# A change to a kernel

A Trainium2 kernel in Tile. Each change is traced through the code before it is run; then its result is given, and at the end why.

## The inputs

From the reference program:

~~~python
D_MODEL = 1024
BATCH = 1
SEQ = 2048
DEPTH = 1
MIX_WIDTH = D_MODEL
S5_WIDTH = D_MODEL // 4
S5_GROUP_DIM = 16
S5_GROUPS = S5_WIDTH // S5_GROUP_DIM
S5_STATE = 64
SSD_INNER = MIX_WIDTH - S5_WIDTH
SSD_HEAD_DIM = 64
SSD_HEADS = SSD_INNER // SSD_HEAD_DIM
SSD_GROUPS = 4
SSD_HPG = SSD_HEADS // SSD_GROUPS
SSD_STATE = 128
SSD_CONV = 4
SSD_CHUNK = 128
SSD_CONV_DIM = SSD_INNER + 2 * SSD_GROUPS * SSD_STATE
IN_COLS = S5_WIDTH + SSD_INNER + SSD_CONV_DIM + SSD_HEADS
MEM_LEN = 256
XA_HEADS = 4
XA_HEAD_DIM = D_MODEL // XA_HEADS
D_FF = 256 * ((8 * D_MODEL // 3 + 255) // 256)
FFN_CONV = 3
NORM_EPS = 1e-6
kernel_name = "hybrid_s5_ssd_xattn_convffn"
~~~

The reference program's inputs, by name, type and shape:

~~~text
x: float32 [1, 2048, 1024]
mem: float32 [1, 256, 1024]
mix_norm_w: float32 [1, 1024]
w_in: float32 [1, 1024, 2828]
s5_lambda_re: float32 [1, 16, 64]
s5_lambda_im: float32 [1, 16, 64]
s5_log_dt: float32 [1, 16]
s5_b_re: float32 [1, 16, 64, 16]
s5_b_im: float32 [1, 16, 64, 16]
s5_c_re: float32 [1, 16, 16, 64]
s5_c_im: float32 [1, 16, 16, 64]
s5_d: float32 [1, 256]
s5_w_glu: float32 [1, 256, 256]
ssd_conv_w: float32 [1, 4, 1792]
ssd_conv_b: float32 [1, 1792]
ssd_dt_bias: float32 [1, 12]
ssd_a_log: float32 [1, 12]
ssd_d: float32 [1, 12]
ssd_norm_w: float32 [1, 768]
w_out: float32 [1, 1024, 1024]
xa_norm_w: float32 [1, 1024]
mem_norm_w: float32 [1, 1024]
xa_wq: float32 [1, 1024, 1024]
xa_wk: float32 [1, 1024, 1024]
xa_wv: float32 [1, 1024, 1024]
xa_wo: float32 [1, 1024, 1024]
ffn_norm_w: float32 [1, 1024]
ffn_w_up: float32 [1, 1024, 5632]
ffn_conv_w: float32 [1, 3, 2816]
ffn_conv_b: float32 [1, 2816]
ffn_w_down: float32 [1, 2816, 1024]
final_norm_w: float32 [1024]
~~~

## The kernel

This version passes the check below. Parts that the changes do not touch are left out, as marked.

~~~python
from contextlib import ExitStack
import numpy as np
import concourse.bass as bass
import concourse.tile as tile
from concourse import mybir
from concourse.masks import make_identity
F32 = mybir.dt.float32
F32R = mybir.dt.float32r
I32 = mybir.dt.int32
AF = mybir.ActivationFunctionType
ALU = mybir.AluOpType
AX = mybir.AxisListType
P = 128
LOG2E = 1.4426950408889634
ROUND = 12582912.0
def flat(a):
    return a.rearrange("p a b -> p (a b)")
def bcol(a, n):
    return a.rearrange("p (a b) -> p a b", b=1).to_broadcast([a.shape[0], a.shape[1], n])
class Kit:
    def __init__(self, tc, cx, n_t, n_raw):
        self.tc, self.nc = tc, tc.nc
        self.V, self.S, self.G, self.TE = tc.nc.vector, tc.nc.scalar, tc.nc.gpsimd, tc.nc.tensor
        ep = cx.enter_context
        self.cp = ep(tc.tile_pool(name="const", bufs=1))
        self.dp = ep(tc.tile_pool(name="dram", bufs=1, space=bass.MemoryType.DRAM))
        self.rp = ep(tc.tile_pool(name="raw", bufs=n_raw))
        self.tp = ep(tc.tile_pool(name="t", bufs=n_t))
        self.pp = ep(tc.tile_pool(name="ps", bufs=8, space=bass.MemoryType.PSUM))
        self.sm = ep(tc.tile_pool(name="small", bufs=4))
        self.fg, self.bg = [], []
        nc = self.nc
        self.ident = self.cp.tile([P, P], F32, name="ident")
        make_identity(nc, self.ident)
        self.m05 = self.cp.tile([P, 1], F32, name="m05")
        nc.vector.memset(self.m05, -0.5)
    def raw(self, n=1024):
        return self.rp.tile([P, n], F32, tag="raw", name="raw")
    def t(self, dt=F32, n=512, p=P):
        return self.tp.tile([p, n], dt, tag="t", name="t")
    def ps(self):
        return self.pp.tile([P, 512], F32, tag="ps", name="ps")
    def step(self, n=1, m=1):
        for lst, k in ((self.fg, n), (self.bg, m)):
            for _ in range(k):
                while lst:
                    try:
                        next(lst[0])
                        break
                    except StopIteration:
                        lst.pop(0)
    def drain(self, bg=False):
        lst = self.bg if bg else self.fg
        while lst:
            try:
                next(lst[0])
            except StopIteration:
                lst.pop(0)
    def halves(self, src, hi, lo):
        self.S.activation(hi, src, AF.Copy)
        self.V.tensor_tensor(lo, src, hi.bitcast(F32), op=ALU.subtract)
    def split(self, src, n=512):
        hi, lo = self.t(F32R, n), self.t(F32R, n)
        self.halves(src, hi, lo)
        return hi, lo
    def split2(self, raw):
        return [self.split(raw[:, 0:512]), self.split(raw[:, 512:1024])]
    def load(self, src):
        raw = self.raw()
        self.nc.sync.dma_start(out=raw, in_=src)
        return raw
    def load2(self, src):
        return self.split2(self.load(src))
    def mm3(self, out, terms, first=True, last=True):
        n = len(terms)
        for i, (lh, ll, rh, rl) in enumerate(terms):
            self.TE.matmul(out, lh, rh, start=first and i == 0, stop=False)
            self.TE.matmul(out, lh, rl, start=False, stop=False)
            self.TE.matmul(out, ll, rh, start=False, stop=last and i == n - 1)
    def rstd(self, out, ss, scale, eps):
        n = out.shape[1]
        self.V.tensor_scalar(out, ss, scale, eps, op0=ALU.mult, op1=ALU.add)
        self.G.tensor_tensor(out, out, self.m05[:, 0:1].to_broadcast([P, n]), op=ALU.pow)
    def norm(self, x, xs, w):
        ss = self.sm.tile([P, 1], F32, tag="ss", name="ss")
        self.S.activation(xs, x, AF.Square, accum_out=ss)
        self.rstd(ss, ss, 1.0 / 1024, 1e-6)
        self.V.scalar_tensor_tensor(xs, x, ss[:, 0:1], w, op0=ALU.mult, op1=ALU.mult)
    def tr4(self, src, hf):
        p = self.ps()
        for q in range(4):
            c = (hf * 4 + q) * 128
            self.TE.transpose(p[:, q * 128:q * 128 + 128], src[:, c:c + 128], self.ident)
        return p
    def exp(self, pool, x, n, tag):
        V = self.V
        def t(nm, dt=F32):
            return pool.tile([P, n], dt, tag=f"{tag}{nm}", name=f"{tag}{nm}")
        r, kf, p, ki = t("r"), t("k"), t("p"), t("i", I32)
        V.tensor_scalar(r, x, -87.0, 88.0, op0=ALU.max, op1=ALU.min)
        V.tensor_scalar(kf, r, LOG2E, ROUND, op0=ALU.mult, op1=ALU.add)
        V.tensor_scalar(kf, kf, ROUND, None, op0=ALU.subtract)
# ... lines 103 to 105 left out
        V.tensor_tensor(p, p, r, op=ALU.mult)
        for c in (1 / 120., 1 / 24., 1 / 6., 0.5, 1.0):
            V.scalar_tensor_tensor(p, p, c, r, op0=ALU.add, op1=ALU.mult)
        V.tensor_scalar(kf, kf, 127.0, None, op0=ALU.add)
        V.tensor_copy(ki, kf)
        V.tensor_scalar(ki, ki, 23, None, op0=ALU.logical_shift_left)
        V.scalar_tensor_tensor(p, p, 1.0, ki.bitcast(F32), op0=ALU.add, op1=ALU.mult)
        return p
class MixerIn:
    def __init__(self, k, cx, a, dram, T):
        self.k, self.a, self.d, self.T, self.NB = k, a, dram, T, T // 512
        nc, tc, V, G = k.nc, k.tc, k.V, k.G
        ep = cx.enter_context
        def pool(nm, bufs):
# ... lines 120 to 125 stand in the diff
        self.cw = c([P, 14, 5], "cw")
        nc.sync.dma_start(out=self.cw, in_=a["ssd_cw"])
        V.tensor_scalar(self.cw, self.cw, 0.5, None, op0=ALU.mult)
        self.dtb = c([12, 1], "dtb")
        nc.sync.dma_start(out=self.dtb, in_=a["ssd_dtb"])
        self.D, self.nw = c([P, 6], "D"), c([P, 6], "nw")
        nc.sync.dma_start(out=self.D, in_=a["ssd_D"])
        nc.sync.dma_start(out=self.nw, in_=a["ssd_nw"])
        V.tensor_scalar(self.nw, self.nw, 0.5, None, op0=ALU.mult)
        al = c([P, 12], "al")
        G.dma_start(out=al, in_=a["ssd_alog"].partition_broadcast(P))
        self.na = c([P, 12], "na")
        V.tensor_scalar(self.na, k.exp(self.sp, al, 12, "ea"), -1.0, None, op0=ALU.mult)
        self.one = c([P, 1], "one")
        V.memset(self.one, 1.0)
        self.tri = c([P, P], "tri")
        V.memset(self.tri, 1.0)
        G.affine_select(out=self.tri, in_=self.tri, pattern=[[1, P]], compare_op=ALU.is_ge, fill=0.0, base=0, channel_multiplier=-1)
# ... lines 144 to 151 left out
        G.affine_select(out=self.last, in_=self.last, pattern=[[0, P]], compare_op=ALU.is_ge, fill=0.0, base=-127, channel_multiplier=1)
# ... lines 153 to 162 left out
        k.halves(wdr, self.wdh, self.wdl)
# ... lines 164 to 166 left out
        for q in self.pk:
            V.memset(q, 0.0)
        self.prev = [self.u() for i in range(2)]
        for q in self.prev:
            V.memset(q, 0.0)
    def u(self, n=384, dt=F32):
# ... lines 173 to 179 stand in the diff
    def norm1_direct(self):
        k = self.k
        hs = [(k.t(F32R), k.t(F32R)) for _ in range(8)]
        for t in range(4):
            xs = self.norm1(t)
            for hf in range(2):
                p = k.tr4(xs, hf)
                for q in range(4):
                    h, l = hs[hf * 4 + q]
                    s, pq = slice(t * 128, t * 128 + 128), p[:, q * 128:q * 128 + 128]
                    k.halves(pq, h[:, s], l[:, s])
        return hs
    def norm1_rest(self):
        k = self.k
        for t in range(4, self.T // 128):
            xs = self.norm1(t)
            yield
            yield
            ht = k.raw()
            for hf in range(2):
                k.S.activation(ht[:, hf * 512:hf * 512 + 512], k.tr4(xs, hf), AF.Copy)
# ... lines 201 to 211 stand in the diff
        self.fetch()
        p = k.ps()
        for part in range(2):
            h, l = w[part]
            k.mm3(p, [(h[:, q * 128:q * 128 + 128], l[:, q * 128:q * 128 + 128], *hs[part * 4 + q]) for q in range(4)], first=part == 0, last=part == 1)
            k.step()
        return p
    def fetch(self):
        if self.order:
            self.ahead.append(self.k.load2(self.a["w_in"][self.order.pop(0)]))
# ... lines 222 to 233 left out
        k.V.scalar_tensor_tensor(xc, th, 1.0, xc, op0=ALU.add, op1=ALU.mult)
        return xc
    def zgate(self, p, i):
# ... lines 237 to 239 left out
        z = self.zp.tile([P, 512], F32, tag=f"z{i}", name="z")
        k.V.scalar_tensor_tensor(z, th, 1.0, p, op0=ALU.add, op1=ALU.mult)
        return z
    def dtprep(self, hs, b):
        k, V, S, TE = self.k, self.k.V, self.k.S, self.k.TE
        p = k.ps()
        k.mm3(p[0:12, :], [(self.wdh[:, q * 12:q * 12 + 12], self.wdl[:, q * 12:q * 12 + 12], *hs[q]) for q in range(8)])
# ... lines 247 to 249 left out
        pt = k.ps()
        for c in range(4):
            TE.transpose(pt[:, c * 12:c * 12 + 12], df[:, c * 128:c * 128 + 128], k.ident[0:12, 0:12])
# ... lines 253 to 258 left out
        V.tensor_scalar(s, e, 2.0, None, op0=ALU.add)
        V.reciprocal(s, s)
        V.tensor_tensor(s, s, e, op=ALU.mult)
        V.tensor_tensor(s2, s, s, op=ALU.mult)
        V.tensor_scalar(q, s2, 1 / 15., 1 / 13., op0=ALU.mult, op1=ALU.add)
        V.tensor_tensor(q, q, s2, op=ALU.mult)
        for c in (1 / 11., 1 / 9., 1 / 7., 1 / 5., 1 / 3.):
            V.scalar_tensor_tensor(q, q, c, s2, op0=ALU.add, op1=ALU.mult)
        V.scalar_tensor_tensor(q, q, 1.0, s, op0=ALU.add, op1=ALU.mult)
        V.tensor_scalar(v, v, 0.0, None, op0=ALU.max)
        dt, da, acs, hr, nacs, E, cd = sm("dt"), sm("da"), sm("acs"), sm("hr", F32R), sm("nacs"), sm("E"), sm("cd")
        V.scalar_tensor_tensor(dt, q, 2.0, v, op0=ALU.mult, op1=ALU.add)
# ... lines 271 to 276 stand in the diff
        pk = self.pk[b % 2]
        V.tensor_copy(hr, acs)
        V.tensor_copy(pk[:, :, 0:12], r4(hr.bitcast(F32)))
        V.tensor_tensor(pk[:, :, 32:44], r4(acs), r4(hr.bitcast(F32)), op=ALU.subtract)
        yield
        pr = k.ps()
        for c in range(4):
            TE.transpose(pr[0:44, c * 128:c * 128 + 128], pk[:, c, :], k.ident)
        rows = k.t(F32R, p=44)
        S.activation(rows, pr[0:44, :], AF.Copy)
        V.tensor_scalar(nacs, acs, -1.0, None, op0=ALU.mult)
        S.activation(E, acs, AF.Exp)
        pc = k.ps()
        TE.matmul(pc[:, 0:48], self.last, acs, start=True, stop=True)
# ... lines 291 to 293 left out
    def ssd(self, b, pr, dd, xs, Bs, Cs, zs, sqacc):
        k, V, S, G, TE = self.k, self.k.V, self.k.S, self.k.G, self.k.TE
        r6 = lambda a: a.rearrange("p (a b) -> p a b", b=64)
        v6 = lambda a, c: bcol(a[:, c * 12 + pr * 6:c * 12 + pr * 6 + 6], 64)
        L = self.lp.tile([P, 4, 6, P], F32, tag="L", name="L")
        for hh in range(6):
            h = pr * 6 + hh
            p = k.ps()
            TE.matmul(p, self.sel[h], dd["rows"], start=True, stop=False)
# ... lines 303 to 309 stand in the diff
            cs = slice(c * 128, c * 128 + 128)
            px = k.ps()
            for i in range(3):
                TE.transpose(px[:, i * 128:i * 128 + 128], xs[i][:, cs], k.ident)
            xdt, xdd = self.u(), self.u()
            V.tensor_tensor(r6(xdt), r6(px[:, 0:384]), v6(dd["dt"], c), op=ALU.mult)
            V.tensor_tensor(r6(xdd), r6(xdt), L[:, c, :, 127:128].to_broadcast([P, 6, 64]), op=ALU.mult)
            pB = k.ps()
            for i in range(2):
                TE.transpose(pB[:, i * 128:i * 128 + 128], Bs[i][:, cs], k.ident)
            Bt = self.u(256)
            S.activation(Bt, pB[:, 0:256], AF.Copy)
            st[c] = [xdt, xdd, Bt]
        def stage_cb(c):
            cs = slice(c * 128, c * 128 + 128)
            pc = k.ps()
            for i in range(2):
                TE.matmul(pc[:, i * 128:i * 128 + 128], Bs[i][:, cs], Cs[i][:, cs], start=True, stop=True)
            M = [self.u() for _ in range(2)]
            for i in range(2):
                m3 = M[i].rearrange("p (h l) -> p h l", h=3)
                V.tensor_tensor(m3, L[:, c, i * 3:i * 3 + 3, :], pc[:, i * 128:i * 128 + 128].rearrange("p (h l) -> p h l", h=1).to_broadcast([P, 3, P]), op=ALU.mult)
            st[c].append(M)
        def stage_y(c):
            cs = slice(c * 128, c * 128 + 128)
            xdt, xdd, Bt, M = st[c]
            po = k.ps()
            for i in range(2):
                o = slice(i * 192, i * 192 + 192)
                TE.matmul(po[:, o], Cs[i][:, cs], self.prev[pr][:, o], start=True, stop=True)
            yo = self.u()
            V.tensor_tensor(r6(yo), r6(po[:, 0:384]), v6(dd["E"], c), op=ALU.mult)
            pS = k.ps()
            for i in range(2):
                o = slice(i * 192, i * 192 + 192)
                TE.matmul(pS[:, o], Bt[:, i * 128:i * 128 + 128], xdd[:, o], start=True, stop=True)
            np_ = self.u()
            V.tensor_tensor(r6(np_), r6(self.prev[pr]), v6(dd["cd"], c), op=ALU.mult)
            V.tensor_tensor(np_, pS[:, 0:384], np_, op=ALU.add)
            self.prev[pr] = np_
            pd = k.ps()
            for h in range(6):
                o = slice(h * 64, h * 64 + 64)
                TE.matmul(pd[:, o], M[h // 3][:, (h % 3) * 128:(h % 3) * 128 + 128], xdt[:, o], start=True, stop=True)
            V.tensor_tensor(yo, pd[:, 0:384], yo, op=ALU.add)
            st[c] = yo
        def stage_out(c):
            cs = slice(c * 128, c * 128 + 128)
            yo = st.pop(c)
            py = k.ps()
            for i in range(3):
                TE.transpose(py[:, i * 128:i * 128 + 128], yo[:, i * 128:i * 128 + 128], k.ident)
            for i in range(3):
                j = pr * 3 + i
                V.scalar_tensor_tensor(gt[i][:, cs], xs[i][:, cs], self.D[:, j:j + 1], py[:, i * 128:i * 128 + 128], op0=ALU.mult, op1=ALU.add)
                V.tensor_tensor(gt[i][:, cs], gt[i][:, cs], zs[j][:, cs], op=ALU.mult)
# ... lines 366 to 380 left out
        for i in range(3):
            j = pr * 3 + i
            if pr == 0 and i == 0:
                S.activation(sqacc, gt[i], AF.Square)
            else:
                sq = k.t()
                S.activation(sq, gt[i], AF.Square)
# ... lines 388 to 402 stand in the diff
        for pr in range(2):
            one += [2 + pr * 3 + i for i in range(3)] + [8 + pr * 3 + i for i in range(3)]
            for i in range(2):
                one += [14 + pr * 2 + i, 18 + pr * 2 + i]
        self.order, self.ahead = one * self.NB, []
        hs = self.norm1_direct()
        self.fetch()
        self.fetch()
# ... lines 411 to 418 stand in the diff
            for i in range(2):
                p = self.proj(hs, i)
                ut = k.t()
                k.S.activation(ut, p, AF.Copy)
                k.nc.scalar.dma_start(out=self.d["u"][i][:, b * 512:b * 512 + 512], in_=ut)
                next(dtp, None)
            for pr in range(2):
                if b == self.NB - 1 and pr == 1:
                    k.bg.append(last)
                for i in range(3):
                    zs[pr * 3 + i] = self.zgate(self.proj(hs, 2 + pr * 3 + i), pr * 3 + i)
                    next(dtp, None)
                xs = [self.conv(self.proj(hs, 8 + pr * 3 + i), pr * 3 + i) for i in range(3)]
# ... lines 432 to 437 stand in the diff
def s5_setup(k, a, d, up, NJ):
    nc, V, G, TE, S = k.nc, k.V, k.G, k.TE, k.S
    sp = d["s5p"]
    sm = lambda nm, dt=F32: sp.tile([P, 16], dt, tag="5" + nm, name=nm)
    def b16(x, n=16):
        return bcol(x, n)
# ... lines 444 to 446 left out
    G.dma_start(out=ld, in_=a["s5_ldt"].partition_broadcast(P))
# ... lines 448 to 454 left out
    x1, ph, kf = sm("x1"), sm("ph"), sm("kf")
    V.tensor_tensor(x1, lr, dt, op=ALU.mult)
    mag = k.exp(sp, x1, 16, "e2")
    V.tensor_tensor(ph, li, dt, op=ALU.mult)
    yield
    V.tensor_scalar(kf, ph, 0.6366197723675814, ROUND, op0=ALU.mult, op1=ALU.add)
    V.tensor_scalar(kf, kf, ROUND, None, op0=ALU.subtract)
# ... lines 462 to 465 left out
    V.tensor_scalar(k0, ki, 1, None, op0=ALU.bitwise_and)
    V.tensor_scalar(k1, ki, 2, None, op0=ALU.bitwise_and)
# ... lines 468 to 473 left out
    V.tensor_tensor(z, ph, ph, op=ALU.mult)
    V.tensor_scalar(s0, z, -1.9515295891e-4, 8.3321608736e-3, op0=ALU.mult, op1=ALU.add)
    V.tensor_tensor(s0, s0, z, op=ALU.mult)
    V.scalar_tensor_tensor(s0, s0, -1.6666654611e-1, z, op0=ALU.add, op1=ALU.mult)
    V.scalar_tensor_tensor(s0, s0, 1.0, ph, op0=ALU.add, op1=ALU.mult)
    V.tensor_scalar(c0, z, 2.443315711809948e-5, -1.388731625493765e-3, op0=ALU.mult, op1=ALU.add)
    V.tensor_tensor(c0, c0, z, op=ALU.mult)
    V.scalar_tensor_tensor(c0, c0, 4.166664568298827e-2, z, op0=ALU.add, op1=ALU.mult)
    V.scalar_tensor_tensor(c0, c0, -0.5, z, op0=ALU.add, op1=ALU.mult)
    V.tensor_scalar(c0, c0, 1.0, None, op0=ALU.add)
    sn, cs = sm("sn"), sm("cs")
    for out, p0, q0, op in ((sn, s0, c0, ALU.add), (cs, c0, s0, ALU.subtract)):
        V.tensor_tensor(out, p0, even, op=ALU.mult)
        V.tensor_tensor(t1, q0, odd, op=ALU.mult)
        V.tensor_tensor(out, out, t1, op=op)
        V.tensor_tensor(out, out, sg, op=ALU.mult)
# ... lines 490 to 493 left out
    V.tensor_tensor(Xr[:, :, 1], mag, cs, op=ALU.mult)
# ... lines 495 to 500 left out
        V.tensor_tensor(xr, br, ar, op=ALU.mult)
        V.tensor_tensor(t, bi, ai, op=ALU.mult)
        V.tensor_tensor(xr, xr, t, op=ALU.subtract)
        V.tensor_tensor(xi, br, ai, op=ALU.mult)
        V.tensor_tensor(t, bi, ar, op=ALU.mult)
        V.tensor_tensor(xi, xi, t, op=ALU.add)
# ... lines 507 to 514 left out
    V.tensor_tensor(den, lr, lr, op=ALU.mult)
    V.tensor_tensor(t1, li, li, op=ALU.mult)
    V.tensor_tensor(den, den, t1, op=ALU.add)
    V.reciprocal(den, den)
    ar, ai = Xr[:, :, 1], Xi[:, :, 1]
    V.tensor_scalar(a1, ar, 1.0, None, op0=ALU.subtract)
# ... lines 521 to 523 left out
        V.tensor_tensor(out, out, t1, op=op)
        V.tensor_tensor(out, out, den, op=ALU.mult)
    big = lambda nm: sp.tile([P, 16, 16], F32, tag="5" + nm, name=nm)
    b1, b2, Ca, Cb, Ba, Bb = (big(n) for n in ("b1", "b2", "Ca", "Cb", "Ba", "Bb"))
    t2 = up(256).rearrange("p (a b) -> p a b", a=16)
# ... lines 529 to 534 left out
    for out, p0, q0, op in ((Ba, b1, b2, ALU.add), (Bb, b2, b1, ALU.subtract)):
        V.tensor_tensor(out, p0, b16(fr), op=ALU.mult)
        V.tensor_tensor(t2, q0, b16(fi), op=ALU.mult)
        V.tensor_tensor(out, out, t2, op=op)
# ... lines 539 to 546 left out
        V.tensor_tensor(o4, m(A), n(X), op=ALU.mult)
        V.tensor_tensor(w4, m(B), n(Y), op=ALU.mult)
        V.tensor_tensor(o, o, w, op=op)
        return o
    def put(dst, src):
        G.dma_start(out=dst.rearrange("g p n -> p g n"), in_=src.rearrange("p (g n) -> p g n", g=4))
    for q in range(4):
        gs = slice(q * 4, q * 4 + 4)
# ... lines 555 to 560 left out
        p = k.ps()
        for i in range(4):
            g = q * 4 + i
            TE.matmul(p[0:16, i * 128:i * 128 + 16], Ba[:, g, :], Ca[:, g, :], start=True, stop=True)
            TE.matmul(p[0:16, i * 128 + 16:i * 128 + 128], Ba[:, g, :], C1[:, i * 128:i * 128 + 112], start=True, stop=True)
# ... lines 566 to 570 left out
        G.memset(Tt, 0.0)
# ... lines 572 to 579 left out
        for w in range(2):
# ... lines 581 to 585 left out
            p = k.ps()
            for i in range(4):
                TE.transpose(p[:, i * 128:i * 128 + 128], WT[:, i * 128:i * 128 + 128], k.ident)
# ... lines 589 to 593 left out
    V.tensor_tensor(r8, mag, mag, op=ALU.mult)
    V.tensor_tensor(r8, r8, r8, op=ALU.mult)
    V.tensor_tensor(r8, r8, r8, op=ALU.mult)
    nst = NJ.bit_length() - 1
    Er, Ei = (sp.tile([P, nst + 3, 16], F32, tag=n, name=n) for n in ("Er", "Ei"))
    V.tensor_copy(Er[:, 0, :], cs)
# ... lines 600 to 602 left out
        V.tensor_tensor(t1, e, f, op=ALU.mult)
        V.tensor_scalar(Ei[:, q + 1, :], t1, 2.0, None, op0=ALU.mult)
        V.tensor_tensor(t1, e, e, op=ALU.mult)
        V.tensor_tensor(u1, f, f, op=ALU.mult)
# ... lines 607 to 630 left out
def stage_s5(k, a, d, T):
    nc, V, S, G, TE = k.nc, k.V, k.S, k.G, k.TE
    NJ = T // 8
    JH = NJ // 128
    with ExitStack() as cx:
        bp = cx.enter_context(k.tc.tile_pool(name="s5big", bufs=12, reuse_waits="tile"))
        big = lambda: bp.tile([P, 1024], F32, tag="b", name="b")
# ... lines 638 to 641 left out
        for jh in range(JH):
# ... lines 643 to 647 left out
            for s in range(0, 8, 2):
# ... lines 649 to 652 left out
                pv = p.rearrange("p (s h g c) -> p s h g c", s=2, h=2, g=8)
                for gh in range(2):
                    o = ut[jh, gh].rearrange("p (g s c) -> p s g c", g=8, s=8)[:, s:s + 2]
                    if gh:
                        S.activation(o, pv[:, :, gh], AF.Copy)
                    else:
                        V.tensor_copy(o, pv[:, :, gh])
# ... lines 660 to 662 left out
        def load(g):
            tab, ww, cct = k.t(), k.t(n=256), k.t(n=384)
            nc.sync.dma_start(out=tab, in_=d["tab"][g].rearrange("p a b -> p (a b)"))
            nc.sync.dma_start(out=ww, in_=d["ww"][g])
            nc.sync.dma_start(out=cct, in_=d["cct"][g])
            kons[g] = (tab, ww, cct)
        def inp(g):
            p = k.ps()
            for jh in range(JH):
                TE.transpose(p[:, jh * 128:jh * 128 + 128], ut[jh, g // 8][:, (g % 8) * 128:(g % 8) * 128 + 128], k.ident)
            us[g] = k.t(n=NJ)
            S.activation(us[g], p[:, 0:NJ], AF.Copy)
        def state(g):
            tab, ww, _ = kons[g]
            p = k.ps()
            for q in range(2):
                TE.matmul(p[:, q * NJ:q * NJ + NJ], ww[:, q * 128:q * 128 + 128], us[g], start=True, stop=True)
# ... lines 680 to 684 left out
            G.memset(p3[:, :, 0:1], 0.0)
            V.tensor_tensor(p3[:, :, 1:NJ + 1], R.rearrange("p (a j) -> p a j", a=1).to_broadcast([P, 2, NJ]), tab.rearrange("p (a j) -> p a j", a=2), op=ALU.mult)
            vs[g] = p3
        def outp(g):
            _, _, cct = kons.pop(g)
            p3, ug = vs.pop(g), us.pop(g)
            if g % 8 == 0:
                for jh in range(JH):
                    yt[jh, g // 8] = big()
            p = k.ps()
            for jh in range(JH):
                js, o = slice(jh * 128, jh * 128 + 128), p[:, jh * 128:jh * 128 + 128]
                TE.matmul(o, ug[:, js], cct[:, 256:384], start=True, stop=False)
                TE.matmul(o, p3[:, 0, js], cct[:, 0:128], start=False, stop=False)
                TE.matmul(o, p3[:, 1, js], cct[:, 128:256], start=False, stop=True)
# ... lines 700 to 703 left out
        def fin(i):
            for jh in range(JH):
                for b in range(2):
                    gf[i, jh * 2 + b] = k.t()
                for t4 in range(2):
                    p = k.ps()
                    for q in range(4):
                        t = t4 * 4 + q
                        TE.transpose(p[:, q * 128:q * 128 + 128], yt[jh, i][:, t * 128:t * 128 + 128], k.ident)
# ... lines 713 to 716 left out
        load(0)
        load(1)
# ... lines 719 to 723 left out
        for g in range(16):
            if g + 2 < 16:
                load(g + 2)
# ... lines 727 to 736 left out
        for b in range(T // 512):
            gs = [k.split(gf[i, b]) for i in range(2)]
            for o in range(2):
                p = k.ps()
                k.mm3(p, [(wgh[:, q * 256 + o * 128:q * 256 + o * 128 + 128], wgl[:, q * 256 + o * 128:q * 256 + o * 128 + 128], *gs[q]) for q in range(2)])
# ... lines 742 to 744 left out
                G.dma_start(out=d["yT"][b * 4:b * 4 + 4, :, o, :].rearrange("c p n -> p c n"), in_=th.rearrange("p (c n) -> p c n", c=4))
                yield
class Memory:
    def __init__(self, k, a, d):
        self.k, self.a, self.d = k, a, d
    def prep(self):
        k, nc = self.k, self.k.nc
        mw = k.raw()
        k.G.dma_start(out=mw, in_=self.a["mem_norm_w"].partition_broadcast(P))
        self.m = [(k.t(F32R), k.t(F32R)) for _ in range(4)]
        for t in range(2):
            x = k.load(self.a["mem"][t * 128:t * 128 + 128, :])
            xs = k.raw()
            k.norm(x, xs, mw)
            yield
            yield
            for hf in range(2):
                p = k.tr4(xs, hf)
                for q in range(2):
                    h, l = (v.rearrange("p (a m) -> p a m", a=2)[:, :, t * 128:t * 128 + 128] for v in self.m[hf * 2 + q])
                    k.halves(p[:, q * 256:q * 256 + 256].rearrange("p (a m) -> p a m", a=2), h, l)
                yield
    def proj(self, name, n=1):
        k = self.k
        out = [(k.t(F32R), k.t(F32R)) for _ in range(4)]
        for dt in range(8):
            w = k.load2(self.a[name][dt])
            p = k.ps()
            o = p[:, 0:256]
            for part in range(2):
                h, l = w[part]
                terms = []
                for q in range(4):
                    mh, ml = self.m[part * 2 + q // 2]
                    s = slice((q % 2) * 256, (q % 2) * 256 + 256)
                    terms.append((h[:, q * 128:q * 128 + 128], l[:, q * 128:q * 128 + 128], mh[:, s], ml[:, s]))
                k.mm3(o, terms, first=part == 0, last=part == 1)
                k.step(n)
            s = slice((dt % 2) * 256, (dt % 2) * 256 + 256)
            k.halves(o, out[dt // 2][0][:, s], out[dt // 2][1][:, s])
        return out
    def scores(self, K, n=1):
        k = self.k
        for h in range(4):
            W = [k.load2(self.a["wqT"][2 * h + q]) for q in range(2)]
            kh, kl = K[h]
            for f2 in range(4):
                p = k.ps()
                for q in range(2):
                    ft = f2 * 2 + q
                    terms = []
                    for e in range(2):
                        wh, wl = W[e][ft // 4]
                        ws, ks = slice((ft % 4) * 128, (ft % 4) * 128 + 128), slice(e * 256, e * 256 + 256)
                        terms.append((wh[:, ws], wl[:, ws], kh[:, ks], kl[:, ks]))
                    k.mm3(p[:, q * 256:q * 256 + 256], terms)
                go = k.t()
                k.S.activation(go, p, AF.Copy)
                k.nc.scalar.dma_start(out=self.d["G"][f2 * 2:f2 * 2 + 2, :, h * 256:h * 256 + 256].rearrange("a p n -> p a n"), in_=go.rearrange("p (a n) -> p a n", a=2))
                k.step(n)
    def values(self, Vt, n=1):
        k = self.k
        for h in range(4):
            W = [k.load2(self.a["wo"][2 * h + q]) for q in range(2)]
            vh, vl = Vt[h]
            for mt in range(2):
                for nh in range(2):
                    p = k.ps()
                    terms = []
                    for e in range(2):
                        s = slice(e * 256 + mt * 128, e * 256 + mt * 128 + 128)
                        terms.append((vh[:, s], vl[:, s], *W[e][nh]))
                    k.mm3(p, terms)
                    vo = k.t()
# ... lines 819 to 825 stand in the diff
    bp = ep(tc.tile_pool(name="bB", bufs=9, reuse_waits="tile"))
    t2p = ep(tc.tile_pool(name="bT", bufs=10, reuse_waits="tile"))
    big = lambda: bp.tile([P, 1024], F32, tag="b", name="b")
    r2 = lambda: t2p.tile([P, 512], F32R, tag="t2", name="t2")
    gp = ep(tc.tile_pool(name="bG", bufs=8, reuse_waits="tile"))
    xaw, ffw = big(), big()
    G.dma_start(out=xaw, in_=a["xa_norm_w"].partition_broadcast(P))
    G.dma_start(out=ffw, in_=a["ffn_norm_w"].partition_broadcast(P))
    def loadw(src):
        return [k.load2(src[kt]) for kt in range(8)]
    def evac(src):
        out = []
        for hf in range(2):
            p = k.tr4(src, hf)
            h, l = r2(), r2()
            k.halves(p, h, l)
            out.append((h, l))
        return out
    def proj(act, W, nh, kts):
        p = k.ps()
        terms = []
        for kt in kts:
            h, l = act[kt // 4]
            s = slice((kt % 4) * 128, (kt % 4) * 128 + 128)
# ... lines 850 to 890 stand in the diff
        ss, rs = (k.sm.tile([P, 1], F32, tag=n, name=n) for n in ("sq", "rq"))
        S.activation(xs, x, AF.Square, accum_out=ss)
        k.rstd(rs, ss, 256.0 / 1024, 256.0 * 1e-6)
        V.tensor_tensor(xs, x, xaw, op=ALU.mult)
        st[t] = [x, rs, evac(xs)]
    def scores(t, mid=None):
        x, rs, act = st[t]
        pe = big()
        mx, su = (k.sm.tile([P, 4], F32, tag=n, name=n) for n in ("mx", "su"))
        for nh in range(2):
            if nh and mid:
                mid()
            p = proj(act, Gw, nh, range(8))
            m2, s2 = mx[:, 2 * nh:2 * nh + 2], su[:, 2 * nh:2 * nh + 2]
            V.tensor_reduce(m2, p.rearrange("p (a b) -> p a b", a=2), axis=AX.X, op=ALU.max)
            V.tensor_scalar(m2, m2, rs[:, 0:1], -1.0, op0=ALU.mult, op1=ALU.mult)
            for j in range(2):
                h = 2 * nh + j
                S.activation(pe[:, h * 256:h * 256 + 256], p[:, j * 256:j * 256 + 256], AF.Exp, bias=mx[:, h:h + 1], scale=rs[:, 0:1], accum_out=su[:, h:h + 1])
            V.reciprocal(s2, s2)
            for j in range(2):
                h = 2 * nh + j
                V.tensor_scalar(pe[:, h * 256:h * 256 + 256], pe[:, h * 256:h * 256 + 256], su[:, h:h + 1], None, op0=ALU.mult)
        st[t] = [x, pe]
    def turn(t):
        st[t][1] = evac(st[t][1])
    def pv(t, mid=None):
        x, act = st[t]
        for nh in range(2):
            if nh and mid:
                mid()
            s = slice(nh * 512, nh * 512 + 512)
            V.tensor_tensor(x[:, s], proj(act, Vw, nh, range(8)), x[:, s], op=ALU.add)
        G.dma_start(out=d["x2"][t * 128:t * 128 + 128, :], in_=x)
        xs = k.raw()
        k.norm(x, xs, ffw)
        st[t] = [xs]
    def h3(t):
        xs, = st.pop(t)
        ht = big()
        for hf in range(2):
# ... lines 932 to 938 stand in the diff
    for t in range(NT):
        if t + 1 < NT:
            scores(t + 1, lambda: turn(t))
        else:
# ... lines 943 to 956 stand in the diff
    nc.sync.dma_start(out=cw, in_=a["ffn_cw"])
    fw = xp.tile([P, 1024], F32, tag="x", name="fw")
# ... lines 959 to 968 stand in the diff
                    r0 = b * BT + t * 128
                    nc.sync.dma_start(out=acc[t], in_=d["x2"][r0:r0 + 128, :])
# ... lines 971 to 983 stand in the diff
            for s in range(2):
                for h in range(NH):
                    p = ps[s][h] = k.ps()
                    terms = []
                    for kt in range(8):
                        wh, wl = wu[s][kt // 4]
                        c = slice((kt % 4) * 128, (kt % 4) * 128 + 128)
                        terms.append((wh[:, c], wl[:, c], *hs[kt][h]))
                    k.mm3(p, terms)
# ... lines 993 to 998 stand in the diff
                V.tensor_scalar(c, gb[h][:, 2:514], cw[:, i, 2:3], cw[:, i, 3:4], op0=ALU.mult, op1=ALU.add)
                for q in (1, 0):
# ... lines 1001 to 1018 stand in the diff
            S.activation(xs, acc[t], AF.Square, accum_out=ss)
# ... lines 1020 to 1029 stand in the diff
        d = dict(h1T=D([T // 512, P, 4096], "h1T"), G=D([8, P, 1024], "Gd"), VW=D([8, P, 1024], "VWd"), u=D([2, P, T], "ud"),
                 yT=D([T // 128, P, 8, 128], "yTd"), x1=D([T, 1024], "x1d"), x2=D([T, 1024], "x2d"), h3T=D([T // 1024, 8, P, 1024], "h3Td"),
                 tab=D([16, P, 2, NJ], "tabd"), ww=D([16, P, 256], "wwd"), cct=D([16, P, 384], "cctd"),
                 rs=k.cp.tile([P, T // 128], F32, name="rs"), r8=k.cp.tile([P, 16], F32, name="r8"))
        mem = Memory(k, a, d)
        with ExitStack() as c2:
            d["s5p"] = c2.enter_context(tc.tile_pool(name="s5p", bufs=1))
            mix = MixerIn(k, c2, a, d, T)
            k.bg.append(s5_setup(k, a, d, mix.u, NJ))
            mix.run(mem.prep())
# ... lines 1040 to 1054 stand in the diff
    cat = np.concatenate
    tiles = lambda w: w.reshape(8, 128, -1, 128).transpose(2, 1, 0, 3).reshape(-1, 128, 1024)
    rows = lambda w: w.reshape(-1, 128, 1024)
    w, wu = z("w_in"), z("ffn_w_up")
    bre, bim, cre, cim = z("s5_b_re").transpose(1, 0, 2), z("s5_b_im").transpose(1, 0, 2), z("s5_c_re").transpose(2, 0, 1), z("s5_c_im").transpose(2, 0, 1)
    o = dict(
# ... lines 1061 to 1063 left out
        wk=tiles(z("xa_wk")), wv=tiles(z("xa_wv")), wqT=rows(z("xa_wq").T), wo=rows(z("xa_wo")), w_out=rows(z("w_out")),
        w_up=wu.reshape(8, 128, 2, 22, 128).transpose(3, 2, 1, 0, 4).reshape(22, 2, 128, 1024), w_down=rows(z("ffn_w_down")),
        ffn_cw=cat([z("ffn_conv_w"), a["ffn_conv_b"]]).reshape(4, 22, 128).transpose(2, 1, 0),
        ssd_cw=cat([z("ssd_conv_w"), a["ssd_conv_b"]]).reshape(5, 14, 128).transpose(2, 1, 0),
        ssd_dtb=z("ssd_dt_bias")[:, None], ssd_alog=z("ssd_a_log"), ssd_D=np.repeat(z("ssd_d"), 64).reshape(6, 128).T, ssd_nw=z("ssd_norm_w").reshape(6, 128).T,
        s5_lre=cat([z("s5_lambda_re").T] * 2), s5_lim=cat([z("s5_lambda_im").T] * 2), s5_ldt=z("s5_log_dt"),
        s5_b1=cat([bre, bim]), s5_b2=cat([bim, bre]), s5_c1=cat([cre, cim]), s5_c2=cat([cim, cre]), s5_dT=z("s5_d").reshape(16, 16).T,
        w_glu=z("s5_w_glu").reshape(2, 128, 256).transpose(1, 0, 2).reshape(128, 512))
    return {n: np.ascontiguousarray(v) for n, v in o.items()}
def kernel(**inputs):
# ... lines 1074 to 1076 left out
    T = a["x"].shape[0]
# ... lines 1078 to 1080 left out
    out = nc.dram_tensor("out", (T, 1024), F32, kind="ExternalOutput").ap()
    with tile.TileContext(nc) as tc:
        trunk(tc, aps, out, T)
    r = _run(nc, [arrays], core_ids=[0])
    return r.results[0]["out"].reshape(1, T, 1024)
~~~

## The check

Each version is built for the chip and then run in the instruction-level simulator with its race detector on. The run must end, and the outputs must be finite and agree with the reference within bounds. A version can fail by a data race, a semaphore race, a deadlock, NaN or inf, wrong values, a read of memory that it has not written, or a refusal by the build. The simulator fills memory that was never written with NaN and refuses most reads of bytes that still belong to an earlier tile. Tile gives a tile its slot at its first write; tiles of one tag take their slots in the order in which the code first writes them, while other ready work may be reordered; a deadlock over slots is found when the kernel is built. The race detector takes semaphore waits and drains, with what follows from them, as order. Queue order serves between TensorE's matmuls and transposes, except in the row-tile case below; on another engine it does not order a compute instruction's write after an earlier compute instruction's read, whatever the distance. It also counts as data races, when nothing orders them, two engines on one PSUM bank and 32-partition quadrant, reads included; two matmuls from different row tiles of one tiling mode into one bank and quadrant; and two Pool instructions in which different Q7 cores both read or both write the same 16 partitions, the cores being counted from each operand's start partition. A wait on an engine's compute instruction covers its earlier compute instructions. Most reads of SBUF or PSUM bytes last written under another tensor's name are refused, padding included.

## Change 1, to the kernel above

~~~diff
--- before.py
+++ after.py
@@ -120,6 +120,10 @@
             return ep(tc.tile_pool(name="a" + nm, bufs=bufs, reuse_waits="tile"))
         self.cp, self.up, self.zp, self.sp, self.lp = pool("C", 1), pool("U", 15), pool("Z", 1), pool("S", 2), pool("L", 1)
         cp = self.cp
+        x3 = flat(self.lp.tile([P, 4, 6, P], F32, tag="L", name="L").rearrange("p c h l -> p c (h l)"))
+        self.x0 = [x3[:, 0:1024], x3[:, 1024:2048], x3[:, 2048:3072], k.raw()]
+        for t in range(4):
+            nc.sync.dma_start(out=self.x0[t], in_=a["x"][t * 128:t * 128 + 128, :])
         c = lambda shape, nm, dt=F32: cp.tile(shape, dt, name=nm)
         self.xw = k.raw()
         G.dma_start(out=self.xw, in_=a["mix_norm_w"].partition_broadcast(P))
@@ -173,7 +177,7 @@
         return self.up.tile([P, n], dt, tag="u", name="u")
     def norm1(self, t):
         k = self.k
-        x = k.load(self.a["x"][t * 128:t * 128 + 128, :])
+        x = self.x0[t] if t < 4 else k.load(self.a["x"][t * 128:t * 128 + 128, :])
         xs = k.raw()
         k.norm(x, xs, self.xw)
         return xs
@@ -201,11 +205,8 @@
                 yield
             b, o = divmod(t * 128, 512)
             k.nc.scalar.dma_start(out=self.d["h1T"][b].rearrange("p (a n) -> p a n", a=8)[:, :, o:o + 128], in_=ht.rearrange("p (a n) -> p a n", a=8))
-    def load_h(self, b):
-        hs = []
-        for c in range(4):
-            hs += self.k.load2(self.d["h1T"][b][:, c * 1024:c * 1024 + 1024])
-        return hs
+    def fetch_h(self, b, cs):
+        return [self.k.load(self.d["h1T"][b][:, c * 1024:c * 1024 + 1024]) for c in cs]
     def proj(self, hs, i):
         k = self.k
         w = self.ahead.pop(0)
@@ -271,6 +272,8 @@
         r4 = lambda a: a.rearrange("p (a b) -> p a b", b=12)
         V.tensor_tensor(r4(da), r4(dt), self.na.rearrange("p (a b) -> p a b", a=1).to_broadcast([P, 4, 12]), op=ALU.mult)
         yield
+        yield
+        yield
         pa = k.ps()
         TE.matmul(pa[:, 0:48], self.tri, da, start=True, stop=True)
         V.tensor_copy(acs, pa[:, 0:48])
@@ -303,7 +306,8 @@
             TE.matmul(p, self.idr, self.mask, start=False, stop=True)
             for c in range(4):
                 S.activation(L[:, c, hh, :], p[:, c * 128:c * 128 + 128], AF.Exp, bias=dd["nacs"][:, c * 12 + h:c * 12 + h + 1])
-            yield
+            if hh % 2:
+                yield
         gt = [k.t() for _ in range(3)]
         st = {}
         def stage_in(c):
@@ -388,15 +392,18 @@
                 V.tensor_tensor(sqacc, sqacc, sq, op=ALU.add)
             S.activation(gt[i], gt[i], AF.Copy, scale=self.nw[:, j:j + 1])
             k.nc.scalar.dma_start(out=self.d["yT"][b * 4:b * 4 + 4, :, 2 + j, :].rearrange("c p n -> p c n"), in_=gt[i].rearrange("p (c n) -> p c n", c=4))
-            yield
+        yield
         if pr == 1:
-            for _ in range(4):
-                yield
-            pq = k.ps()
-            for c in range(4):
-                TE.matmul(pq[:, c:c + 1], sqacc[:, c * 128:c * 128 + 128], self.one, start=True, stop=True)
-            k.rstd(self.d["rs"][:, b * 4:b * 4 + 4], pq[:, 0:4], 0.25 / 768, 1e-6)
-            yield
+            k.bg.insert(0, self.ssq(b, sqacc))
+    def ssq(self, b, sqacc):
+        k = self.k
+        yield
+        yield
+        pq = k.ps()
+        for c in range(4):
+            k.TE.matmul(pq[:, c:c + 1], sqacc[:, c * 128:c * 128 + 128], self.one, start=True, stop=True)
+        k.rstd(self.d["rs"][:, b * 4:b * 4 + 4], pq[:, 0:4], 0.25 / 768, 1e-6)
+        yield
     def run(self, last):
         k = self.k
         one = [0, 1]
@@ -411,8 +418,10 @@
         k.bg.insert(0, self.norm1_rest())
         for b in range(self.NB):
             if b:
-                hs = self.load_h(b)
-            sqacc = self.zp.tile([P, 512], F32, tag="sqa", name="sqa")
+                hs = [pair for raw in hraw for pair in k.split2(raw)]
+                hs += [pair for raw in self.fetch_h(b, (2, 3)) for pair in k.split2(raw)]
+                k.step(4)
+            sqacc = self.zp.tile([P, 512], F32, tag="sqa", name="sqa", bufs=2)
             zs = [None] * 6
             dtp = self.dtprep(hs, b)
             next(dtp)
@@ -432,6 +441,8 @@
                 Bs, Cs = [], []
                 for i in range(2):
                     Bs.append(self.conv(self.proj(hs, 14 + pr * 2 + i), 6 + pr * 2 + i))
+                    if pr == 1 and i == 1 and b + 1 < self.NB:
+                        hraw = self.fetch_h(b + 1, (0, 1))
                     Cs.append(self.conv(self.proj(hs, 18 + pr * 2 + i), 10 + pr * 2 + i))
                 k.drain()
                 k.fg.append(self.ssd(b, pr, self.dd, xs, Bs, Cs, zs, sqacc))
@@ -819,7 +830,7 @@
                     k.S.activation(vo, p, AF.Copy)
                     k.nc.scalar.dma_start(out=self.d["VW"][2 * h + mt][:, nh * 512:nh * 512 + 512], in_=vo)
                     k.step(n)
-def stage_b(k, cx, a, d, T, BT=1024):
+def stage_b(k, cx, a, d, T, early, BT=1024):
     nc, tc, V, S, G = k.nc, k.tc, k.V, k.S, k.G
     NT = T // 128
     ep = cx.enter_context
@@ -850,41 +861,8 @@
             terms.append((h[:, s], l[:, s], *W[kt][nh]))
         k.mm3(p, terms)
         return p
-    W = loadw(a["w_out"])
-    ys = {}
-    def yprep(t):
-        raw = k.load(d["yT"][t].rearrange("p a b -> p (a b)"))
-        act = []
-        for hf in range(2):
-            h, l = r2(), r2()
-            k.halves(raw[:, hf * 512:hf * 512 + 512], h, l)
-            act.append((h, l))
-        x = big()
-        nc.sync.dma_start(out=x, in_=a["x"][t * 128:t * 128 + 128, :])
-        ys[t] = (act, x)
-    yprep(0)
-    yprep(1)
+    st = {}
     Gw = []
-    for t in range(NT):
-        if t + 2 < NT:
-            yprep(t + 2)
-        act, x = ys.pop(t)
-        for nh in range(2):
-            s = slice(nh * 512, nh * 512 + 512)
-            p2 = proj(act, W, nh, range(2, 8))
-            p1 = proj(act, W, nh, [0, 1])
-            V.scalar_tensor_tensor(x[:, s], p2, d["rs"][:, t:t + 1], x[:, s], op0=ALU.mult, op1=ALU.add)
-            V.scalar_tensor_tensor(x[:, s], p1, 0.5, x[:, s], op0=ALU.mult, op1=ALU.add)
-        G.dma_start(out=d["x1"][t * 128:t * 128 + 128, :], in_=x)
-        if t >= NT - 8:
-            kt = t - (NT - 8)
-            raw, pair = k.load(d["G"][kt]), []
-            for nh in range(2):
-                h, l = (gp.tile([P, 512], F32R, tag="g", name="g") if kt >= 6 else k.t(F32R) for _ in range(2))
-                k.halves(raw[:, nh * 512:nh * 512 + 512], h, l)
-                pair.append((h, l))
-            Gw.append(pair)
-    st = {}
     def prep(t):
         x, xs = big(), k.raw()
         nc.sync.dma_start(out=x, in_=d["x1"][t * 128:t * 128 + 128, :])
@@ -932,7 +910,41 @@
             S.activation(ht[:, hf * 512:hf * 512 + 512], k.tr4(xs, hf), AF.Copy)
         b, o = divmod(t * 128, BT)
         nc.scalar.dma_start(out=d["h3T"][b].rearrange("kt p n -> p kt n")[:, :, o:o + 128], in_=ht.rearrange("p (a n) -> p a n", a=8))
-    prep(0)
+    W = loadw(a["w_out"])
+    ys = {}
+    def yprep(t):
+        raw = k.load(d["yT"][t].rearrange("p a b -> p (a b)"))
+        act = []
+        for hf in range(2):
+            h, l = r2(), r2()
+            k.halves(raw[:, hf * 512:hf * 512 + 512], h, l)
+            act.append((h, l))
+        x = big()
+        nc.sync.dma_start(out=x, in_=a["x"][t * 128:t * 128 + 128, :])
+        ys[t] = (act, x)
+    yprep(0)
+    yprep(1)
+    for t in range(NT):
+        if t + 2 < NT:
+            yprep(t + 2)
+        act, x = ys.pop(t)
+        for nh in range(2):
+            s = slice(nh * 512, nh * 512 + 512)
+            p2 = proj(act, W, nh, range(2, 8))
+            p1 = proj(act, W, nh, [0, 1])
+            V.scalar_tensor_tensor(x[:, s], p2, d["rs"][:, t:t + 1], x[:, s], op0=ALU.mult, op1=ALU.add)
+            V.scalar_tensor_tensor(x[:, s], p1, 0.5, x[:, s], op0=ALU.mult, op1=ALU.add)
+        G.dma_start(out=d["x1"][t * 128:t * 128 + 128, :], in_=x)
+        if t == NT - 2:
+            prep(0)
+        if t >= NT - 8:
+            kt = t - (NT - 8)
+            raw, pair = k.load(d["G"][kt]), []
+            for nh in range(2):
+                h, l = (gp.tile([P, 512], F32R, tag="g", name="g") if kt >= 6 else k.t(F32R) for _ in range(2))
+                k.halves(raw[:, nh * 512:nh * 512 + 512], h, l)
+                pair.append((h, l))
+            Gw.append(pair)
     scores(0)
     Vw = loadw(d["VW"])
     prep(1)
@@ -943,14 +955,30 @@
             turn(t)
         if t >= 1:
             h3(t - 1)
-        pv(t, (lambda: prep(t + 2)) if t + 2 < NT else None)
-    h3(NT - 1)
-def stage_c(k, cx, a, d, out, T, NF=22, BT=1024, GR=2):
+        if t == NT - 1:
+            early.send(None)
+        pv(t, (lambda: prep(t + 2)) if t + 2 < NT else (lambda: early.send(None)) if t == NT - 1 else None)
+    return lambda: h3(NT - 1)
+class Early:
+    def __init__(self, k, a, d):
+        self.load = lambda kt: k.load2(d["h3T"][0, kt])
+        self.wu = lambda s: k.load2(a["w_up"][0, s])
+        self.got, self.n = [], 0
+    def send(self, _):
+        self.n += 1
+        if self.n == 1:
+            self.w = [self.wu(s) for s in range(2)]
+            self.got += [self.load(kt) for kt in range(2)]
+        elif self.n == 2:
+            self.got += [self.load(kt) for kt in range(2, 5)]
+        else:
+            self.got += [self.load(kt) for kt in range(5, 8)]
+def stage_c(k, cx, a, d, out, T, first, tail, NF=22, BT=1024, GR=2):
     nc, tc, V, S, G = k.nc, k.tc, k.V, k.S, k.G
-    NH, NT = BT // 512, BT // 128
+    NH, NT, NB = BT // 512, BT // 128, T // BT
     ep = cx.enter_context
     xp = ep(tc.tile_pool(name="cX", bufs=NT + 1, reuse_waits="tile"))
-    t2p = ep(tc.tile_pool(name="cT", bufs=12, reuse_waits="tile"))
+    t2p = ep(tc.tile_pool(name="cT", bufs=18, reuse_waits="tile"))
     cp = ep(tc.tile_pool(name="cC", bufs=1, reuse_waits="tile"))
     t2 = lambda n=512, dt=F32: t2p.tile([P, n], dt, tag="t2", name="t2")
     cw = cp.tile([P, NF, 4], F32, name="cw")
@@ -959,10 +987,12 @@
     G.dma_start(out=fw, in_=a["final_norm_w"].partition_broadcast(P))
     halo = cp.tile([P, NF, 2], F32, name="halo")
     V.memset(halo, 0.0)
-    for b in range(T // BT):
-        hs = [k.load2(d["h3T"][b, kt]) for kt in range(8)]
+    first.send(None)
+    hs, wu = first.got, first.w
+    for b in range(NB):
         acc = [None] * NT
-        def down(grp):
+        def down(ids, acts):
+            wd = [k.load2(a["w_down"][i]) for i in ids]
             for t in range(NT):
                 if acc[t] is None:
                     acc[t] = xp.tile([P, 1024], F32, tag="x", name="acc")
@@ -971,13 +1001,11 @@
                 s = slice((t % 4) * 128, (t % 4) * 128 + 128)
                 for nh in range(2):
                     p = k.ps()
-                    k.mm3(p, [(ah[t // 4][0][:, s], ah[t // 4][1][:, s], *wd[nh]) for ah, wd in grp])
+                    k.mm3(p, [(ah[t // 4][0][:, s], ah[t // 4][1][:, s], *w[nh]) for ah, w in zip(acts, wd)])
                     o = acc[t][:, nh * 512:nh * 512 + 512]
                     V.tensor_tensor(o, p, o, op=ALU.add)
-        pend, cur = None, []
+        pend, ids, acts = [], [], []
         for i in range(NF):
-            wu = [k.load2(a["w_up"][i, s]) for s in range(2)]
-            wd = k.load2(a["w_down"][i])
             ps = [[None] * NH for _ in range(2)]
             gb = [t2(514) for _ in range(NH)]
             act = []
@@ -993,6 +1021,11 @@
                     if s == 0:
                         G.tensor_copy(gb[h][:, 0:2], halo[:, i, :] if h == 0 else gb[h - 1][:, 512:514])
                         S.activation(gb[h][:, 2:514], p, AF.Copy)
+            if tail:
+                tail()
+                tail = None
+            if i + 1 < NF:
+                wu = [k.load2(a["w_up"][i + 1, s]) for s in range(2)]
             G.tensor_copy(halo[:, i, :], gb[NH - 1][:, 512:514])
             for h in range(NH):
                 c = t2()
@@ -1001,18 +1034,22 @@
                     V.scalar_tensor_tensor(c, gb[h][:, q:q + 512], cw[:, i, q:q + 1], c, op0=ALU.mult, op1=ALU.add)
                 S.activation(c, c, AF.Silu)
                 V.tensor_tensor(c, c, ps[1][h], op=ALU.mult)
-                ah, al = k.t(F32R), k.t(F32R)
+                ah, al = t2(dt=F32R), t2(dt=F32R)
                 k.halves(c, ah, al)
                 act.append((ah, al))
-            cur.append((act, wd))
+            ids.append(i)
+            acts.append(act)
             if pend:
-                down(pend)
-                pend = None
-            if len(cur) == GR:
-                pend, cur = cur, []
-        for grp in (pend, cur):
-            if grp:
-                down(grp)
+                down(*pend)
+                pend = []
+            if len(ids) == GR:
+                pend, ids, acts = (ids, acts), [], []
+        if b + 1 < NB:
+            hs = [k.load2(d["h3T"][b + 1, kt]) for kt in range(8)]
+            wu = [k.load2(a["w_up"][0, s]) for s in range(2)]
+        for grp in (pend, (ids, acts)):
+            if grp and grp[0]:
+                down(*grp)
         for t in range(NT):
             xs = k.raw()
             ss = k.sm.tile([P, 1], F32, tag="ss", name="ss")
@@ -1020,10 +1057,10 @@
             k.rstd(ss, ss, 1.0 / 1024, 1e-6)
             V.scalar_tensor_tensor(xs, acc[t], ss[:, 0:1], fw, op0=ALU.mult, op1=ALU.mult)
             r0 = b * BT + t * 128
-            nc.sync.dma_start(out=out[r0:r0 + 128, :], in_=xs)
+            G.dma_start(out=out[r0:r0 + 128, :], in_=xs)
 def trunk(tc, a, out, T):
     with ExitStack() as cx:
-        k = Kit(tc, cx, 58, 4)
+        k = Kit(tc, cx, 53, 6)
         nc = k.nc
         D = lambda shape, nm: k.dp.tile(shape, F32, name=nm)
         NJ = T // 8
@@ -1040,15 +1077,18 @@
             k.drain(bg=True)
             K = mem.proj("wk")
             k.drain()
+            k.drain(bg=True)
         k.fg.append(stage_s5(k, a, d, T))
         Vt = mem.proj("wv", 2)
         mem.scores(K, 2)
         mem.values(Vt, 2)
         k.drain()
         with ExitStack() as c2:
-            stage_b(k, c2, a, d, T)
+            first = Early(k, a, d)
+            tail = stage_b(k, c2, a, d, T, first)
+            tail()
         with ExitStack() as c2:
-            stage_c(k, c2, a, d, out, T)
+            stage_c(k, c2, a, d, out, T, first, None)
 def layout(inp):
     a = {n: np.asarray(v) for n, v in inp.items()}
     z = lambda n: a[n][0]
~~~

### Trace

1. The hunks, in order.
- `__init__`: a new tile of tag `L` ([P,4,6,128], 3072 fp32 columns) holds x rows 0..383, and one `raw` tile holds rows 384..511. Four sync DMAs fill them.
- `norm1`: t < 4 reads `x0[t]`.
- `load_h` becomes `fetch_h`, which loads only (tag `raw`, `h1T`).
- `dtprep`: two more yields.
- `ssd`: a yield on odd `hh` only.
- `ssd` end: one yield; the sum of squares moves to `ssq` on `k.bg` (tag `ps`, `sqacc`, `d["rs"]`).
- `run`: `hs` is built from `hraw` plus chunks 2 and 3; `k.step(4)`; `sqa` gets 2 slots.
- `run`: chunks 0 and 1 of block b+1 are prefetched into `raw`.
- `stage_b`: new argument; the `w_out` loop moves below the closures; `prep(0)` moves to t = 14.
- `stage_b` end: two `early.send` calls at t = 15; `h3(15)` is returned as `tail`; new class `Early` (tags `raw`, `t`); `cT` goes from 12 to 18 slots.
- `stage_c`: `hs` and `wu` come from `Early`; `wd` is loaded inside `down`; `wu` is prefetched; `ah, al` move to tag `t2`; the output DMA moves to GpSimd.
- `trunk`: `Kit(tc, cx, 53, 6)`, so tag `t` goes from 58 to 53 slots and `raw` from 4 to 6; one more `k.drain(bg=True)`.

2. Space. Tag `t` loses 5 × 2080 = 10400 bytes and `raw` gains 2 × 4096 = 8192. In the mixer `sqa` adds 2048, for a net change of -160. Stage b shrinks by 2208. Stage c is near the limit, so it is added up in bytes:
- `t` 53 × 2080 = 110240, `raw` 24576, `cX` 9 × 4096 = 36864.
- `cT` 18 × 2080 (514 × 4 = 2056, padded to 32) = 37440.
- `cw` 352, `halo` 192, `const` 512 + 32 + 64 + 64 = 672, `small` 5 tags × 4 × 32 = 640.

The total is 210976. The Trainium skill, "SBUF — State Buffer", leaves about 208 KiB (212992 bytes) per partition after the descriptor scratch. The printed tiles fit with about 1,900 bytes over.

3. `x0`. Are the bytes written under their own name before the read? The three slices cover columns 0..3071 of the new `L` tile, and each is written by its DMA before `norm1` reads it. The last read is `norm1(2)` in `norm1_direct`. The `L` of `ssd(0, 0)` then takes the single slot. `x0[3]` and `xw` hold 2 of the 6 `raw` slots, leaving 4 for `xs` and the loads.

4. Prefetch of `h1T[b+1]`. Is the load traced after the store? `norm1_rest` sits first on `k.bg`. For each t it has two yields plus one per `hf`, 4 in all, and the DMA is traced on the next resume. Block 1 (t = 4..7) is therefore stored after 17 steps. Each `proj` calls `k.step()` twice. Block 0 has 22 projections, and the fetch follows the 21st, at 42 steps or more. `ssq` is first inserted only after block 0's second `ssd` ends. Blocks 2 and 3 need 33 and 49 steps plus the `ssq` steps, and their fetches come at about 86 and 130 steps. All three loads read written data.

5. `ssq`. It is queued when `ssd(b, 1)` ends during block b+1, and it needs three background steps. `sqacc` of block b is read during block b+1, which later writes the other slot that `bufs=2` provides. The last `ssq` is queued during the final `k.drain()` and is run by the added `k.drain(bg=True)` inside the `with`, so `rs[:, 12:16]` is written before stage b reads it. The mixer's demand on tag `t` depends on `conv` and `zgate` lines that are left out, so it cannot be counted.

6. Tag `t` in the `w_out` loop. `load2` returns `split2`, which is two `split` calls of `hi, lo`, so 4 tiles. `loadw` over 8 `kt` holds 32.
- `Gw` takes `k.t(F32R)` for kt = 0..5, which is 24 tiles; kt = 6 and 7 use the 8 slots of `gp`.
- After t = 12 (kt = 4) the count is 32 + 20 = 52.
- At t = 13 the first `h` takes slot 53, and its `l` has no slot until `W` is released after t = 15.

Can t = 14 and 15 run meanwhile? `yprep(15)` was traced before that point. `prep(0)` needs one `big`, one `raw` and 4 `r2` beside the 4 of `act` 15, which is 8 of 10. None of these is tag `t`. With ready work reordered, this is a stall that resolves.

7. Tag `t` in the attention loop. `scores(t)` reads `proj(act, Gw, nh, range(8))` for every t up to 15, so the 24 `Gw` tiles stay live until `scores(15)`. `Vw = loadw(d["VW"])` asks for 32 more, and `pv(t)` reads `proj(act, Vw, nh, range(8))` from t = 0. The demand is 24 + 32 = 56, which fitted the old 58 and exceeds 53. With 29 slots free, kt = 0..6 take 28 and the `hi` of kt = 7, nh = 0 takes the last. The `lo` of that pair waits for a release.

8. Who can release a slot? `pv(0)` at nh = 0 needs that `lo` in `self.TE.matmul(out, lh, rl, ...)` of its eighth term, so it cannot finish. No `Vw` tile is free before `pv(15)`. A `Gw` tile is free only once `scores(15)` has read it, which needs `prep(15)`.
- Each `prep(t)` writes `x = big()`, and that `x` is held until `pv(t)` adds into it and stores it.
- Pool `bB` has 9 slots. `xaw` is read by every `prep` and `ffw` by every `pv`, so 7 remain for `x`, `pe` and `ht`.
- With no `pv` complete, `x` of t = 0..15 would need 16 slots.
- In addition, `ht` of `h3(0)` precedes later `big` tiles in tag order, and it depends on `pv(0)`.

So `pv(0)` waits on a `t` slot, the slot waits on `scores(15)`, and `scores(15)` waits on slots and writes behind `pv(0)`. No reordering breaks this cycle.

9. `Early`. At t = 15 the sends add 8 + 8 + 12 = 28 tiles beside `Vw`'s 32, which is 60. The second half of `pv(15)` needs only `ps`, and it then frees `Vw`, so these would only stall. `h3T[0]` is complete after `h3(7)`, well before the loads.

10. `stage_c`. Tag `t` holds `hs` 32, the next `wu` 8 and `wd` 8, which is 48 of 53. Tag `t2` at i = 2 holds 8 pending activations, 2 `gb`, 2 `c` and 4 new tiles, which is 16 of 18. At i = 21, `pend` becomes ([20, 21], acts) and is flushed after the loop; the empty group is skipped by `grp[0]`. `hs` for block 1 is rebound after its last use, and `h3T[1]` was completed by `tail()` in `trunk`. The output DMA is fp32 to fp32 from SBUF, which is legal on GpSimd.

11. Weighing. The printed space fits, and the new reads in steps 3 to 5 and 9 find written data. The overflows in steps 6 and 9 resolve by reordering. The overflow in steps 7 and 8, 56 tiles live together against 53 slots, holds on every schedule. It is a deadlock over slots, which is found when the kernel is built and so before any simulated race or wrong value. The uncounted mixer demand could only produce the same kind of failure earlier. The forecast is a deadlock.

Verdict before the run: it deadlocks (chance of passing: 3 in 100).

### Result

The version deadlocked.

~~~text
DeadlockException: Deadlock detected!
Tile t_11509 (needed by I-11511, InstTensorTensor from kernel.py::61) is waiting for a slot of tag 't' (without tag= or offset=, a tile's tag is its name) of pool 't' (bufs=53); all of that tag's slots are held by t_10805, t_10806, t_10809, t_10810, t_10884, t_10885, t_10888, t_10889, t_10963, t_10964, t_10967, t_10968, t_11042, t_11043, t_11046, t_11047, t_11121, t_11122, t_11125, t_11126, t_11200, t_11201, t_11204, t_11205, t_11438, t_11439, t_11442, t_11443, t_11448, t_11449, t_11452, t_11453, t_11458, t_11459, t_11462, t_11463, t_11468, t_11469, t_11472, t_11473, t_11478, t_11479, t_11482, [cut]
If the tiles on a line above must be live at the same time, raise bufs= for their tag or give some of them another tag.
  line 1122, in kernel: with tile.TileContext(nc) as tc:
~~~

## Trying a fix

Steps 7 and 8 found it: `t_11509`, wanted by the `lo` subtract at line 61, is the 56th live tile of tag `t` against `bufs=53`. The printed holders, cut after `t_11482`, begin with the 24 tiles of `Gw`, `t_10805` to `t_11205`; the `Vw` tiles from `t_11438` follow.

~~~diff
--- before.py
+++ after.py
@@ -941,7 +941,13 @@
             kt = t - (NT - 8)
             raw, pair = k.load(d["G"][kt]), []
+            if kt == 5:
+                wide = [k.rp.tile([P, 1024], F32R, tag="raw", name="raw") for _ in range(2)]
             for nh in range(2):
-                h, l = (gp.tile([P, 512], F32R, tag="g", name="g") if kt >= 6 else k.t(F32R) for _ in range(2))
-                k.halves(raw[:, nh * 512:nh * 512 + 512], h, l)
+                s = slice(nh * 512, nh * 512 + 512)
+                if kt == 5:
+                    h, l = wide[0][:, s], wide[1][:, s]
+                else:
+                    h, l = (gp.tile([P, 512], F32R, tag="g", name="g") if kt >= 6 else k.t(F32R) for _ in range(2))
+                k.halves(raw[:, s], h, l)
                 pair.append((h, l))
             Gw.append(pair)
~~~

With kt = 5 in two `raw` tiles, `Gw` keeps 20 slots of `t`; with 32 for `W` or `Vw` that is 52 of 53. No space is added. Four `raw` slots remain, the count before the change, until `scores(15)` frees two. `Early` still overfills `t` at 60, but `pv(15)` needs no new `t` tile and frees `Vw`. The main risk is a fault in later stages that the deadlock hid; a pass is likelier than not. Chance of passing: 77 in 100.

The patched version passed the check.

The run confirms the cure in the check, though not on a chip: `Gw` and `Vw` hold 52 of 53 slots, and no line of the change is undone. It gives up two `raw` slots from t = 13 to `scores(15)`. "the 56th live tile" is false: it is the 54th, 56 being the total demand. "overfills `t` at 60" is false: `Early`'s sends reach 48, then 44.

## Why change 1 failed

The deciding rule comes from the check and the message: tiles of one tag that must be live together cannot outnumber `bufs`, and reordering helps only if some holder can be released without the waiting tile. The `Gw` and `Vw` lines stood in the passing kernel, where 58 slots covered their 56. The change lowered the count to 53 and left that demand as it was.

On a chip. The build stops while the instructions are being ordered, so no program exists and nothing reaches a chip.

The trace in hindsight. Steps 7 and 8 decided it. Step 9 overcounts, and step 11 repeats it as an overflow: the 16 `Vw` tiles of nh = 0 have their last read in the first half of `pv(15)`, before the second `early.send`. The demand is therefore 32 + 16 = 48 at the first send and 16 + 28 = 44 at the second.

The build got past the shortage that step 6 foresaw at t = 13. That step dates the release of `W` too late: its `nh = 0` tiles have their last read in the first half of t = 15, not after it. Step 5 left the mixer's demand on `t` open because lines of `conv` and `zgate` are left out; the reported stop came later, in `stage_b`. Steps 9 and 10 lie beyond that stop. The patched version ran them and passed with 53 slots of `t` still in place, so no second fault appeared there.

To carry over. When a change lowers `bufs` for a tag or adds to its live tiles, count in every stage that uses the tag, including untouched ones, the tiles that must be live at the same time. If the sum exceeds the slots, check whether any holder can be released without the waiting tile.
